# A change to a kernel

A Trainium2 kernel in raw Bass. Each change is traced through the code before it is run; then its result is given, and at the end why.

## The inputs

From the reference program:

~~~python
D_MODEL = 1024
BATCH = 1
SEQ = 256
DEPTH = 2
GRID_W = 64
CTX_LEN = 256
HEAD_DIM = 64
ROPE_THETA = 10000.0
NORM_EPS = 1e-6
Q_BLOCK = 128
NEG_INF = -1e30
ADA_CHUNKS = 6
NA_HEADS = 8
NA_WIN_H = 8
NA_WIN_W = 16
DIFF_HEADS = 4
DIFF_V_DIM = 2 * HEAD_DIM
GQA_Q_HEADS = 8
GQA_KV_HEADS = 2
GQA_GROUP = GQA_Q_HEADS // GQA_KV_HEADS
MLA_HEADS = 8
MLA_NOPE = 64
MLA_ROPE = 32
MLA_QK = MLA_NOPE + MLA_ROPE
MLA_V = 64
MLA_Q_RANK = 256
MLA_KV_RANK = 128
D_FF = 2816
N_EXPERTS = 8
TOP_K = 2
D_FF_EXPERT = 3584
MOE_BLOCK = 128
N_EVEN = (DEPTH + 1) // 2
N_ODD = DEPTH // 2
EVEN_COLS = (NA_HEADS * HEAD_DIM, NA_HEADS * HEAD_DIM, NA_HEADS * HEAD_DIM,
             DIFF_HEADS * 2 * HEAD_DIM, DIFF_HEADS * 2 * HEAD_DIM, DIFF_HEADS * DIFF_V_DIM)
ODD_COLS = (GQA_Q_HEADS * HEAD_DIM, GQA_KV_HEADS * HEAD_DIM, GQA_KV_HEADS * HEAD_DIM,
            MLA_Q_RANK, MLA_KV_RANK, MLA_ROPE)
EVEN_IN = sum(EVEN_COLS)
ODD_IN = sum(ODD_COLS)
~~~

The reference program's inputs, by name, type and shape:

~~~text
x: float32 [1, 256, 1024]
c: float32 [1, 1024]
ctx: float32 [1, 256, 1024]
c_ctx: float32 [1024]
ada_w: float32 [2, 1024, 6144]
ada_b: float32 [2, 6144]
norm1_g: float32 [2, 1024]
norm2_g: float32 [2, 1024]
ev_w_in: float32 [1, 1024, 3072]
ev_w_out: float32 [1, 1024, 1024]
na_q_g: float32 [1, 64]
na_k_g: float32 [1, 64]
na_rpb: float32 [1, 8, 15, 31]
diff_q_g: float32 [1, 64]
diff_k_g: float32 [1, 64]
diff_lq1: float32 [1, 64]
diff_lk1: float32 [1, 64]
diff_lq2: float32 [1, 64]
diff_lk2: float32 [1, 64]
diff_subln_g: float32 [1, 128]
ffn_w_gate: float32 [1, 1024, 2816]
ffn_w_up: float32 [1, 1024, 2816]
ffn_w_down: float32 [1, 2816, 1024]
od_w_in: float32 [1, 1024, 1184]
od_w_out: float32 [1, 1024, 1024]
gqa_q_g: float32 [1, 64]
gqa_k_g: float32 [1, 64]
mla_cq_g: float32 [1, 256]
mla_w_uq: float32 [1, 256, 768]
mla_ckv_g: float32 [1, 128]
mla_w_ukv: float32 [1, 128, 1024]
mla_q_g: float32 [1, 96]
mla_k_g: float32 [1, 96]
moe_router: float32 [1, 1024, 8]
moe_w1: float32 [1, 8, 1024, 3584]
moe_w3: float32 [1, 8, 1024, 3584]
moe_w2: float32 [1, 8, 3584, 1024]
~~~

## The kernel

This version passes the check below. Parts that the changes do not touch are left out, as marked.

~~~python
import math
from contextlib import ExitStack
import numpy as np
import concourse.bass as bass
from concourse import mybir
F32 = mybir.dt.float32
F32R = mybir.dt.float32r
I32 = mybir.dt.int32
ALU = mybir.AluOpType
ACT = mybir.ActivationFunctionType
AX = mybir.AxisListType
P = 128
D = 1024
KT = D // P
S_LAT = 256
S_ALL = 512
GRID_W = 64
HD = 64
NA_WIN_W = 16
# ... lines 20 to 23 left out
D_FF = 2816
FT = D_FF // P
# ... lines 26 to 34 left out
RING = 4
SLOT = 4096
MRING = 3
UNIT = SLOT // 2
# ... lines 39 to 44 stand in the diff
       ("diff_subln_g", 128), ("diff_lq1", 64), ("diff_lk1", 64), ("diff_lq2", 64), ("diff_lk2", 64)]
VEC_AT = {}
# ... lines 47 to 59 left out
def rope_table(dim, tile):
    pos = np.arange(tile * P, tile * P + P)
    half = dim // 4
# ... lines 63 to 70 left out
def shape_constants():
# ... lines 72 to 82 left out
    c0 = np.clip(col - NA_WIN_W // 2, 0, GRID_W - NA_WIN_W)
# ... lines 84 to 87 left out
class Chain:
    def __init__(self, eng, sem, reg=None, per=0):
        self.eng, self.sem, self.reg, self.per, self.n = eng, sem, reg, per, 0
    def after(self, ins):
        ins.then_inc(self.sem, 1)
        self.n += 1
        self.eng.wait_ge(self.sem, self.n if self.reg is None else self.reg * self.per + self.n)
def build_kernel(nc, a, out):
    with ExitStack() as ctx:
        def sb(name, shape, dt=F32):
            return ctx.enter_context(nc.sbuf_tensor(name, shape, dt))
        def sem(name):
            return ctx.enter_context(nc.semaphore(name))
# ... lines 101 to 107 stand in the diff
        adab = sb("adab", [P, 2, 48])
        ng = sb("ng", [P, 2, 2, KT])
        ada = sb("ada", [P, 2, 48, 2])
        amod = sb("amod", [P, 2, 2, KT, 2])
        ss = sb("ss", [P, 4, 8])
# ... lines 113 to 116 left out
        mx = sb("mx", [P, 64])
        nmx = sb("nmx", [P, 64])
        sums = sb("sums", [P, 64])
        rsum = sb("rsum", [P, 64])
        lamt = sb("lamt", [P, 8])
# ... lines 122 to 132 stand in the diff
        xgr = sb("xgr", [P, 2, KT, CAP], F32R)
        ytok = sb("ytok", [P, D])
        pgT = sb("pgT", [P, S_LAT])
        hidtok = sb("hidtok", [P, 2, QF * P])
        sg = sb("sg", [P, 2, QF * P])
        sel = sb("sel", [P, 2, CAP])
        gsel = sb("gsel", [P, 2, CAP])
        ps = [ctx.enter_context(nc.psum_tensor(f"ps{b}", [P, 512], F32)) for b in range(8)]
        def cv(name, lo=0, hi=None):
# ... lines 142 to 151 left out
        def area(o, *dims):
            n = int(np.prod(dims))
            v = work[:, o:o + n]
            if len(dims) == 2:
                v = v.rearrange("p (a b) -> p a b", b=dims[1])
            if len(dims) == 3:
                v = v.rearrange("p (a b c) -> p a b c", b=dims[1], c=dims[2])
            return v
# ... lines 160 to 166 stand in the diff
        KdT = area(4096, 8, S_ALL)
        Vc = area(8192, 4, 128)
        Vd = area(8704, 4, 512)
# ... lines 170 to 176 stand in the diff
            n = int(np.prod(dims))
            v = btf[:, 2 * D + o:2 * D + o + n]
# ... lines 179 to 187 left out
        sq = [scr[:, i, :] for i in range(4)]
        rt, rstd = scr[:, 4, :], scr[:, 5, :]
        tn = [scr[:, 6 + i, :] for i in range(3)]
        acc = scr[:, 2:6, :]
# ... lines 192 to 197 stand in the diff
        order += [("W0", 0), ("A0b", 0), ("A0b", 1), ("W0", 1), ("A0b", 2), ("W0", 2), ("A0b", 3), ("A0b", 4),
# ... lines 199 to 205 stand in the diff
        def slot_of(g):
            return g % RING
        def rslot(g):
            return ring3[:, :] if slot_of(g) == RING - 1 else ring012[:, slot_of(g), :]
        def slot3(g, w):
            return rslot(g).rearrange("p (a b) -> p a b", b=w)
        def loads_upto(g):
            return sum(2 if order[q][0] in ("F0", "U1") else 1 for q in range(slot_of(g), g + 1, RING))
# ... lines 214 to 218 left out
        s_ones = sem("ones_set")
        slot_full = [sem(f"slot_full{i}") for i in range(RING)]
# ... lines 221 to 223 left out
        ada_rd = sem("modulation_turns_taken")
        acc_st = sem("modulation_partial_steps")
# ... lines 226 to 232 stand in the diff
        p_step = sem("pool_step")
        a_step = sem("act_step")
        gain_rd = sem("gains_prepared")
        lam_in = sem("lambda_dots_ready")
        lam_ex = sem("lambda_exps_ready")
# ... lines 238 to 243 stand in the diff
                        ("done", "squared", "reduced", "root", "taken", "normed", "rotated", "turned", "stored")}
        att = {}
        for nm in ("A0", "A1"):
            att[nm] = {k: sem(f"att{nm}_{k}") for k in
                       ("score", "max", "exp", "mixed", "turned", "copied", "pv", "out", "osq", "ored",
                        "oroot", "otok", "oturned", "ostored")}
# ... lines 250 to 260 stand in the diff
        rt_mm = sem("router_logits_done")
        rt_sel = sem("router_choice_ready")
# ... lines 263 to 282 left out
        m_ya = sem("expert_sum_copied_by_act")
        m_yb = sem("expert_sum_copied_by_dve")
# ... lines 285 to 290 stand in the diff
        for j in range(8):
            released[at["A0b", j]] = (acc_rd, j + 1)
        for j in range(12):
            released[at["A1", j]] = (acc_rd, 8 + j + 1)
        for j in range(6):
            released[at["W0", j]] = (proj["L0"]["done"], 4 * j + 4)
        for j, n in enumerate((2, 6, 10)):
            released[at["W1", j]] = (proj["L1"]["done"], n)
        released[at["U1", 0]] = (proj["UQ"]["done"], 12)
        for nm in ("O0", "O1"):
# ... lines 301 to 309 stand in the diff
            return ap.rearrange("p (a b) -> p a b", b=b)
        units = {"L0": [], "L1": [], "UQ": []}
        nv = 0
        for j in range(6):
            for t in range(4):
                u = len(units["L0"])
                g = at["W0", j]
                un = dict(g=g, t=t, lhs=[hT[:, k, t * P:(t + 1) * P] for k in range(KT)],
                          w=[slot3(g, 512)[:, k, :] for k in range(KT)], width=512, bank=u % 4,
                          last=(t == 3), copies=[], groups=[])
                if j in (2, 5):
                    c0 = 0 if j == 2 else 512
# ... lines 322 to 335 left out
        for c, t in [(0, 0), (0, 1)] + [(1, t) for t in range(4)] + [(2, t) for t in range(4)]:
# ... lines 337 to 342 left out
            un = dict(g=g, t=t, lhs=[hT[:, k, t * P:(t + 1) * P] for k in range(KT)],
                      w=[wv[:, k, 0:width] for k in range(KT)], width=width, bank=b,
                      last=(t == (1 if c == 0 else 3)), copies=[], groups=[], sq=ps[b][:, 0:min(width, 512)])
# ... lines 346 to 350 left out
            elif c == 1:
# ... lines 352 to 359 left out
                if t < 2:
                    cq = tb[:, 256:512].unsqueeze(1)
                    un["groups"].append(dict(src=ps[b][:, 256:512].unsqueeze(1), sq=(256, 512), nh=1, hd=256,
                                             dst=cq, gain=vv("mla_cq_g"), outs=[cq], rope=None))
# ... lines 364 to 424 left out
        def att_plan(layer):
            items, pvs, groups = [], [], []
            tiles = range(4) if layer == 0 else range(2)
            for t in tiles:
# ... lines 429 to 431 left out
                for half in range(2):
                    gp = dict(t=t, half=half)
                    if layer == 0 and half == 0:
                        for h in range(8):
# ... lines 436 to 439 left out
                            pvs.append(dict(items=[len(items) - 1], nk=nk, ob=4 + len(pvs) % 2, dv=64,
                                            v=[V0[:, kt, h * 64:h * 64 + 64] for kt in kts],
                                            dst=O0[:, t, h * 64:h * 64 + 64]))
                    elif layer == 0:
                        for h in range(4):
                            for m in range(2):
                                rows = slice(64 * m, 64 * m + 64)
                                items.append(dict(q=QT0[2][rows, h, t * P:(t + 1) * P],
                                                  k=QT0[3][rows, h, k0:512], nk=nk, scale=1.0, bias=None))
                            pvs.append(dict(items=[len(items) - 2, len(items) - 1], nk=nk, ob=4 + len(pvs) % 2,
                                            dv=128, v=[V0[:, kt, 512 + h * 128:512 + h * 128 + 128] for kt in kts],
                                            dst=O0[:, t, 512 + h * 128:512 + h * 128 + 128]))
                    elif half == 0:
                        for h in range(8):
                            rows = slice(64 * (h % 2), 64 * (h % 2) + 64)
# ... lines 455 to 457 left out
                            pvs.append(dict(items=[len(items) - 1], nk=nk, ob=4 + len(pvs) % 2, dv=64,
                                            v=[Vc[:, kt, kv * 64:kv * 64 + 64] for kt in kts],
                                            dst=O1[:, t, h * 64:h * 64 + 64]))
                    else:
                        for h in range(8):
                            items.append(dict(q=QdT[0:MLA_QK, h, t * P:(t + 1) * P], k=KdT[0:MLA_QK, h, :], nk=nk,
                                              scale=float(MLA_QK) ** -0.5, bias=None))
                            pvs.append(dict(items=[len(items) - 1], nk=nk, ob=4 + len(pvs) % 2, dv=64,
                                            v=[Vd[:, kt, h * 64:h * 64 + 64] for kt in kts],
                                            dst=O1[:, t, 512 + h * 64:512 + h * 64 + 64]))
# ... lines 468 to 487 left out
        def _(sp):
            def load(g, dst, src, wait=True):
                if g >= RING and wait:
                    sp.wait_ge(*released[g - RING])
                sp.dma_start(dst, src).then_inc(slot_full[slot_of(g)], 16)
# ... lines 493 to 495 left out
            sp.dma_start(xT[:, :, 0:S_LAT], a["xT"].rearrange("(k p) n -> p k n", p=P)).then_inc(s_x, 16)
            sp.dma_start(xT[:, :, S_LAT:S_ALL], a["ctxT"].rearrange("(k p) n -> p k n", p=P)).then_inc(s_x, 16)
            square = {"A0a": (a["ada_w"][0], 0), "A0b": (a["ada_w"][0], 2048), "A1": (a["ada_w"][1], 0),
                      "W0": (a["ev_w_in"], 0), "O0": (a["ev_w_out"], 0), "W1": (a["od_w_in"], 0),
                      "O1": (a["od_w_out"], 0)}
            for g, (nm, j) in enumerate(order):
                if (nm, j) == ("W1", 2):
                    load(g, rslot(g)[:, 0:KT * 160].rearrange("p (a b) -> p a b", b=160), cols(a["od_w_in"], 1024, 160))
                elif nm in square:
                    w, c0 = square[nm]
                    load(g, slot3(g, 512), cols(w, c0 + 512 * j, 512))
                elif nm == "F0":
# ... lines 508 to 517 stand in the diff
            w13 = [a[n].rearrange("e (k p) (c n) -> e c p k n", p=P, n=QF * P) for n in ("moe_w1", "moe_w3")]
            w2 = a["moe_w2"].rearrange("e (c f p) n -> e c p f n", p=P, f=QF)
# ... lines 520 to 524 left out
            def expert_load(e, c, sem_, value):
                sp.wait_ge(sem_, value)
                dst, src = expert_chunk(e, c)
                sp.dma_start(dst, src).then_inc(mslot_full[c % MRING], 16)
# ... lines 529 to 540 left out
            sp.dma_start(out.rearrange("(k p) n -> p k n", p=P), xT[:, :, 0:S_LAT]).then_inc(s_out, 16)
            sp.wait_ge(s_out, 16)
        @block.gpsimd
        def _(pool):
            ch = Chain(pool, p_step)
# ... lines 546 to 554 left out
            def rotate(nm):
                s = proj[nm]
                for un in units[nm]:
                    if not un["groups"]:
                        continue
                    if un.get("assembled"):
                        pool.wait_ge(s["normed"], un["nth_assembled"])
                    else:
                        pool.wait_ge(s["taken"], un["x"] + 1)
                    for gr in un["groups"]:
                        nh, hd = gr["nh"], gr["hd"]
                        gb = gr["gain"].unsqueeze(1).to_broadcast([P, nh, hd])
                        if gr["rope"] is None:
                            for o in gr["outs"]:
                                ch.after(pool.tensor_tensor(o, gr["dst"], gb, ALU.mult))
                            continue
                        cos, sin, r0, rl = gr["rope"]
                        ch.after(pool.tensor_tensor(gr["dst"], gr["dst"], gb, ALU.mult))
                        q = rl // 4
                        x = gr["dst"][:, :, r0:r0 + rl]
                        va = ra[:, 0:nh * rl].rearrange("p (h d) -> p h d", d=rl)
                        vb = rb[:, 0:nh * rl].rearrange("p (h d) -> p h d", d=rl)
                        pool.tensor_tensor(va, x, cos.unsqueeze(1).to_broadcast([P, nh, rl]), ALU.mult)
                        x4 = x.rearrange("p h (a c q) -> p h a c q", a=2, c=2)
                        b4 = vb.rearrange("p h (a c q) -> p h a c q", a=2, c=2)
                        s4 = sin.rearrange("p (a c q) -> p a c q", a=2, c=2)
                        for c in range(2):
                            for ax in range(2):
                                ins = pool.tensor_tensor(b4[:, :, ax, c, :], x4[:, :, ax, 1 - c, :],
                                                         s4[:, ax, c, :].unsqueeze(1).to_broadcast([P, nh, q]), ALU.mult)
                        ch.after(ins)
# ... lines 586 to 593 stand in the diff
            act.dma_start(adab[:, :, :].rearrange("p a b -> p (a b)"), a["adab"]).then_inc(s_cst, 16)
            act.dma_start(ng[:, :, :, :].rearrange("p a b c -> p (a b c)"), a["ng"]).then_inc(s_cst, 16)
# ... lines 596 to 599 left out
            act.activation(scond[:, :], cond[:, :], ACT.Silu).then_inc(s_scond, 1)
            def root(nm, nt, summed=1):
                s = norm[nm]
                act.wait_ge(s["summed"], summed)
                act.activation(rt[:, 0:nt], ps[6][:, 0:nt], ACT.Sqrt, bias=eps[:, 0:1], scale=1.0 / D)\
                   .then_inc(s["root"], 1)
            def shift(nm, l, w, nt):
                s = norm[nm]
                n = 0
                for c in range(nt // S_LAT):
                    for k in range(KT):
                        n += 1
                        act.wait_ge(s["scaled"], n)
                        hv = hT[:, k, c * S_LAT:(c + 1) * S_LAT]
                        act.activation(hv, hv, ACT.Identity, bias=ada[:, l, 24 * w + k, c:c + 1])\
                           .then_inc(s["ready"], 1)
            def proj_act(nm):
                s = proj[nm]
                def squares(un):
                    v = un["v"]
                    if un.get("assembled"):
# ... lines 621 to 627 left out
                def root(un):
# ... lines 629 to 631 left out
                    for gr in un["groups"]:
                        ins = act.activation(rt8[:, v % 4, o:o + gr["nh"]], ss[:, v % 4, o:o + gr["nh"]], ACT.Sqrt,
                                             bias=eps[:, 0:1], scale=1.0 / gr["hd"])
                        o += gr["nh"]
                    ins.then_inc(s["root"], 1)
                def store(un):
                    v = un["v"]
                    act.wait_ge(s["turned"], v + 1)
                    bank = ps[4 + v % 2]
                    dst, rows = un["store"]
# ... lines 642 to 654 left out
            def att_act(nm):
                s, pl = att[nm], plans[nm]
                nst = 0
                for i in range(NSTEP[nm]):
                    if i < len(pl["items"]):
# ... lines 660 to 663 left out
                        act.activation(prob[i % 4][:, 0:it["nk"]], ps[i % 2][:, 0:it["nk"]], ACT.Exp,
                                       bias=nmx[:, i % 64:i % 64 + 1], scale=it["scale"],
                                       accum_out=sums[:, i % 64:i % 64 + 1]).then_inc(s["exp"], 1)
                    for j in pv_at(pl, i - 2):
# ... lines 668 to 671 left out
                        act.activation(probT[j % 2][:, 0:nk], ps[2 + j % 2][:, 0:nk], ACT.Copy).then_inc(s["copied"], 1)
                    for gp in closes(pl, i):
                        if gp["sub"]:
                            act.wait_ge(s["out"], gp["pv1"])
                            act.activation(sq[gp["e"] % 2], gp["otok"], ACT.Square).then_inc(s["osq"], 1)
# ... lines 677 to 686 left out
            for k in range(KT):
                if k >= 4:
                    act.wait_ge(norm["n00"]["summed"], k - 3)
                act.activation(sq[k % 4], xT[:, k, :], ACT.Square).then_inc(norm["n00"]["square"], 1)
            act.wait_ge(eps_set, 1)
            root("n00", S_ALL, KT)
            for j in range(4):
# ... lines 694 to 696 left out
                act.activation(adar[0:2, j % 2, :], ps[j % 2][0:2, :], ACT.Copy).then_inc(ada_row, 1)
            shift("n00", 0, 0, S_ALL)
            act.wait_ge(lam_in, 1)
            act.activation(lamt[:, 2:4], lamt[:, 0:2], ACT.Exp).then_inc(lam_ex, 1)
# ... lines 701 to 715 stand in the diff
            proj_act("UQ")
            att_act("A1")
            root("n11", S_LAT)
            shift("n11", 1, 1, S_LAT)
            for t in range(2):
                for hh in range(2):
                    act.wait_ge(tok_t, 2 * t + hh + 1)
                    act.activation(htok[:, t, hh * 512:(hh + 1) * 512], ps[2 * t + hh][:, :], ACT.Copy).then_inc(tok_rd, 1)
# ... lines 724 to 728 left out
            def tokens_high(n):
                for hh in range(2):
                    act.wait_ge(m_gat, hh + 1 if n is None else n * 2 + (hh + 1))
                    act.activation(xgr[:, 0, 4 * hh:4 * hh + 4, :], v3(ps[4 + hh][:, :], CAP), ACT.Copy)\
                       .then_inc(m_xh, 1)
            def sum_copy(n):
                act.wait_ge(m_pe, n * NU + URING)
                act.activation(ytok[:, 0:512], ps[0][:, :], ACT.Copy).then_inc(m_ya, 1)
            tokens_high(None)
            with act.Fori(0, total) as n:
                for h in range(NU):
# ... lines 740 to 756 left out
                    act.activation(whi[:, h % URING, :], mslot[(h // 2) % MRING][:, (h % 2) * UNIT:(h % 2 + 1) * UNIT],
                                   ACT.Copy).then_inc(m_hi, 1)
            sum_copy(total)
        @block.vector
        def _(dve):
            ch = Chain(dve, d_step)
# ... lines 763 to 766 left out
            dve.tensor_scalar(vv("diff_subln_g"), vv("diff_subln_g"), 1.0 - LAM_INIT, None, ALU.mult).then_inc(gain_rd, 1)
# ... lines 768 to 770 left out
            dve.tensor_reduce(lamt[:, 0:2], v3(dots[:, 0:128], 64), AX.X, ALU.add).then_inc(lam_in, 1)
            def lam_dve():
                dve.wait_ge(lam_ex, 1)
                ch.after(dve.tensor_tensor(lamt[:, 4:5], lamt[:, 3:4], lamt[:, 2:3], ALU.subtract))
                ch.after(dve.tensor_scalar(lamt[:, 5:6], lamt[:, 4:5], -LAM_INIT, None, ALU.add))
            def bias_dve():
                dve.wait_ge(s_bt, 16 * 16)
                btv = bt[:, :, :, :].rearrange("p h u c -> p (h u) c")
# ... lines 779 to 804 stand in the diff
                ch.after(dve.scalar_tensor_tensor(out=amod[:, l, w, :, 0:nc_], in0=ada[:, l, 24 * w + 8:24 * w + 16, 0:nc_],
                                                  scalar=1.0, in1=ng[:, w, l, :].unsqueeze(2).to_broadcast([P, KT, nc_]),
                                                  op0=ALU.add, op1=ALU.mult))
            def norm_dve(nm, l, w, nt):
                s = norm[nm]
                dve.wait_ge(s["root"], 1)
                ch.after(dve.reciprocal(rstd[:, 0:nt], rt[:, 0:nt]))
                for c in range(nt // S_LAT):
                    for k in range(KT):
                        tc = slice(c * S_LAT, (c + 1) * S_LAT)
                        dve.scalar_tensor_tensor(out=hT[:, k, tc], in0=xT[:, k, tc], scalar=amod[:, l, w, k, c:c + 1],
                                                 in1=rstd[:, tc], op0=ALU.mult, op1=ALU.mult).then_inc(s["scaled"], 1)
            def proj_dve(nm, between=lambda x: None):
                s, us = proj[nm], units[nm]
                def first(x, un):
                    if un["copies"]:
                        if un["groups"] and not un.get("assembled"):
# ... lines 822 to 826 left out
                        if un.get("assembled") or not un["groups"]:
                            ins.then_inc(s["taken"], 1)
                    if un["groups"]:
# ... lines 830 to 832 left out
                        for gr in un["groups"]:
                            lo, hi = gr["sq"]
# ... lines 835 to 848 left out
                        ins = dve.tensor_tensor(gr["dst"], gr["src"],
                                                rs8[:, v % 4, o:o + gr["nh"]].unsqueeze(2)
                                                .to_broadcast([P, gr["nh"], gr["hd"]]), ALU.mult)
# ... lines 852 to 875 left out
                            ch.after(dve.tensor_tensor(b3, b3, it["bias"], ALU.add))
# ... lines 877 to 899 left out
                            dve.tensor_copy(pv["dst"], o).then_inc(s["out"], 1)
                        else:
                            c = pv["items"][0] % 64
                            dve.tensor_scalar(pv["dst"], o, rsum[:, c:c + 1], None, ALU.mult).then_inc(s["out"], 1)
# ... lines 904 to 915 left out
            def out_dve(nm, l, nc_, after):
                s = outp[nm]
                nt = nc_ * S_LAT
                for d in range(KT):
# ... lines 920 to 933 left out
                    if d == KT - 1:
                        ins.then_inc(norm[after]["square"], 1)
# ... lines 936 to 938 left out
            dve.tensor_tensor(adam[:, 0:16, :], ps[7][:, 0:32].rearrange("p (m c) -> p m c", c=2),
                              adabm[:, 0:16].unsqueeze(2).to_broadcast([P, 16, 2]), ALU.add).then_inc(ada_rd, 1)
# ... lines 941 to 953 left out
            proj_dve("L0", between)
            acc_take(6, 40, 2)
            acc_take(7, 44, 2)
# ... lines 957 to 1006 stand in the diff
            mod(1, 1, 1)
            norm_dve("n10", 1, 0, S_ALL)
            proj_dve("L1")
            proj_dve("UQ")
# ... lines 1011 to 1030 left out
            dve.tensor_tensor(R(5), R(2), R(4), ALU.add).then_inc(rt_sel, 1)
            dve.tensor_tensor(ro[:, 7, 0, 0:2], col[1], col[0], ALU.subtract).then_inc(rt_ein, 1)
# ... lines 1033 to 1076 left out
            def add(n, i):
# ... lines 1078 to 1087 left out
            with dve.Fori(0, total) as n:
                for h in range(NU):
# ... lines 1090 to 1099 left out
                    if h % 4 == 2 and 0 <= j < 7:
                        dve.wait_ge(m_hh, n * 7 + (j + 1))
                        hs = slice(QF * j, QF * j + QF)
                        dve.tensor_tensor(hidr[:, 1, hs, :], v3(ps[2 + j % 2][:, :], CAP),
                                          hidr[:, 0, hs, :].bitcast(F32), ALU.subtract).then_inc(m_hl, 1)
                    if h == 9:
                        choose(gsel, n, gf).then_inc(m_gsel, 1)
                    if h == 17:
                        dve.wait_ge(m_pgt, n + 1)
                        dve.tensor_copy(pgT[:, :], ps[0][:, 0:S_LAT]).then_inc(m_pg, 1)
# ... lines 1110 to 1114 left out
                    dve.tensor_tensor(wlo[:, h % URING, :], mslot[(h // 2) % MRING][:, (h % 2) * UNIT:(h % 2 + 1) * UNIT],
                                      whi[:, h % URING, :].bitcast(F32), ALU.subtract).then_inc(m_lo, 1)
            sum_copy(total)
            for i in range(4):
# ... lines 1119 to 1126 stand in the diff
                pe.matmul(ps[6][:, 0:nt], ones[:, :], total[:, 0:nt], start=True, stop=True).then_inc(s["summed"], 1)
            def ada_first():
# ... lines 1129 to 1148 left out
            def ada_sum(n, par, nq, i=None):
                pe.wait_ge(acc_rd, n + 1 if i is None else i * 2 + (n + 1))
                for m in range(4):
                    for q in range(nq):
                        c = 2 * m + q
                        ins = pe.matmul(ps[6 + n % 2][:, c:c + 1], acc[:, 2 * par + q, m * P:(m + 1) * P], ones[:, 0:1],
                                        start=True, stop=True)
                ins.then_inc(sum_rd, 1)
# ... lines 1157 to 1241 left out
            for k in range(KT):
                pe.wait_ge(norm["n00"]["square"], k + 1)
                pe.matmul(ps[6][:, :], ones[:, :], sq[k % 4], start=(k == 0), stop=(k == KT - 1))\
                  .then_inc(norm["n00"]["summed"], 1)
# ... lines 1246 to 1251 left out
            proj_pe("L0", between)
            pe.wait_ge(take_rd, 8)
            pe.wait_ge(proj["L0"]["stored"], NV["L0"])
            pe.wait_ge(proj["L0"]["taken"], len(units["L0"]))
# ... lines 1256 to 1301 stand in the diff
            proj_pe("UQ")
            pe.wait_ge(proj["UQ"]["stored"], NV["UQ"])
            pe.wait_ge(proj["UQ"]["taken"], len(units["UQ"]))
            att_pe("A1", "UQ")
            out_pe("O1", "A1", S_LAT)
            norm_pe("n11", S_LAT, sq[0])
            pe.wait_ge(norm["n11"]["ready"], KT)
# ... lines 1309 to 1352 left out
            with pe.Fori(0, total) as n:
                for h in range(NU):
                    c, half = h // 2, h % 2
                    hi, lo = whi[:, h % URING, :], wlo[:, h % URING, :]
# ... lines 1357 to 1359 left out
                    if c < 14:
                        j, part = c // 2, c % 2
                        if part == 0 and half == 0 and j != 1:
                            pe.wait_ge(m_mul, n * 7 + (2 if j == 0 else j + 1))
                        bank = ps[4 + 2 * (j % 2) + part]
# ... lines 1365 to 1417 left out
    lo = GRID_W - NA_WIN_W
# ... lines 1419 to 1442 left out
~~~

## The check

Each version is built for the chip and then run in the instruction-level simulator with its race detector on. The run must end, and the outputs must be finite and agree with the reference within bounds. A version can fail by a data race, a semaphore race, a deadlock, NaN or inf, wrong values, a read of memory that it has not written, or a refusal by the build. The simulator fills memory that was never written with NaN and refuses most reads of bytes that still belong to an earlier tile. The race detector takes semaphore waits and drains, with what follows from them, as order. Queue order serves between TensorE's matmuls and transposes, except in the row-tile case below; on another engine it does not order a compute instruction's write after an earlier compute instruction's read, whatever the distance. It also counts as data races, when nothing orders them, two engines on one PSUM bank and 32-partition quadrant, reads included; two matmuls from different row tiles of one tiling mode into one bank and quadrant; and two Pool instructions in which different Q7 cores both read or both write the same 16 partitions, the cores being counted from each operand's start partition. A wait on an engine's compute instruction covers its earlier compute instructions. Most reads of SBUF or PSUM bytes last written under another tensor's name are refused, padding included.

## Change 1, to the kernel above

~~~diff
--- before.py
+++ after.py
@@ -39,6 +39,10 @@
 NU = 42
 URING = 3
 MCH = 21
+HALF_T = (12, 10)
+NUF = 4 * (FT // 2) + 4 * 8
+UF = 2
+FU = 1024
 QF = 4
 VEC = [("na_q_g", 64), ("na_k_g", 64), ("diff_q_g", 64), ("diff_k_g", 64), ("gqa_q_g", 64),
        ("gqa_k_g", 64), ("mla_cq_g", 256), ("mla_ckv_g", 128), ("mla_q_g", 96), ("mla_k_g", 96),
@@ -101,7 +105,6 @@
         xT = sb("xT", [P, KT, S_ALL])
         cst = sb("cst", [P, CST_N])
         vec = sb("vec", [P, VEC_N])
-        bt = sb("bt", [P, 8, 6, GRID_W])
         ones = sb("ones", [P, P])
         cond = sb("cond", [P, 16])
         scond = sb("scond", [P, 16])
@@ -122,11 +125,25 @@
         rtr = sb("rtr", [P, KT, NE])
         nit = sb("nit", [P, 1], I32)
         ring012 = sb("ring", [P, RING - 1, SLOT])
+        with ExitStack() as scope:
+            bt = scope.enter_context(nc.sbuf_tensor("bt", [P, 8, 6, GRID_W], F32))
+        with ExitStack() as scope:
+            fsa = scope.enter_context(nc.sbuf_tensor("fsa", [P, 3, FU], F32R))
+        etab = sb("etab", [P, 3 * FU])
         with ExitStack() as early:
             ring3 = early.enter_context(nc.sbuf_tensor("ring3", [P, SLOT], F32))
             work = early.enter_context(nc.sbuf_tensor("work", [P, 16384], F32))
             hT = early.enter_context(nc.sbuf_tensor("hT", [P, KT, S_ALL], F32))
             scr = early.enter_context(nc.sbuf_tensor("scr", [P, 11, 512], F32))
+        with ExitStack() as dense:
+            dense.enter_context(nc.sbuf_tensor("ring3_kept", [P, SLOT], F32))
+            hTl = dense.enter_context(nc.sbuf_tensor("hTl", [P, KT, S_ALL], F32R))
+            hidh = dense.enter_context(nc.sbuf_tensor("hidh", [P, HALF_T[0], S_ALL], F32R))
+            hidl = dense.enter_context(nc.sbuf_tensor("hidl", [P, HALF_T[0], S_ALL], F32R))
+            hTh = dense.enter_context(nc.sbuf_tensor("hTh", [P, KT, S_ALL], F32R))
+            dense.enter_context(nc.sbuf_tensor("scr_kept", [P, 6, 512], F32))
+            fsb = dense.enter_context(nc.sbuf_tensor("fsb", [P, FU], F32R))
+        assert 16384 == (KT + 2 * HALF_T[0]) * S_ALL
         whi = sb("whi", [P, URING, UNIT], F32R)
         wlo = sb("wlo", [P, URING, UNIT], F32R)
         hidr = sb("hidr", [P, 2, FTE, CAP], F32R)
@@ -160,7 +177,7 @@
         QT0 = [area(2048 * j, 4, S_ALL) for j in range(4)]
         V0 = area(8192, 4, 1024)
         O0 = area(12288, 4, 1024)
-        hid = area(0, FT, S_ALL)
+        hraw = area(4096, KT, S_ALL)
         QcT = area(0, 4, S_LAT)
         KcT = area(1024, 2, S_ALL)
         QdT = area(2048, 8, S_LAT)
@@ -170,7 +187,7 @@
         cqT = area(10752, 2, S_LAT)
         ckvT = area(11264, 1, S_ALL)[:, 0, :]
         O1 = area(12288, 2, 1024)
-        btf = bt[:, :, :, :].rearrange("p a b c -> p (a b c)")
+        btf = etab[:, :]
         htok = btf[:, 0:2 * D].rearrange("p (a b) -> p a b", b=D)
         NI = ROUNDS * NE + 1
         def tail(o, *dims):
@@ -192,6 +209,8 @@
         adar = scr[:, 6:8, :]
         ra, rb = scr[:, 9, :], scr[:, 10, :]
         prob = [scr[:, 2 + i, :] for i in range(4)]
+        hbuf = [scr[:, 8 + i, :] for i in range(2)]
+        uhi, ulo = [fsa[:, 0, :], fsa[:, 1, :]], [fsa[:, 2, :], fsb[:, :]]
         probT = [scr[:, 9 + i, :] for i in range(2)]
         kda = [scr[:, 2 + i, 0:384].rearrange("p (h d) -> p h d", d=MLA_QK) for i in range(2)]
         order = [("A0a", j) for j in range(4)]
@@ -199,7 +218,9 @@
                   ("W0", 3), ("A0b", 5), ("W0", 4), ("A0b", 6), ("A0b", 7), ("W0", 5), ("O0", 0), ("O0", 1)]
         for j in range(FT // 2):
             order += [("F0", j), ("A1", j)]
-        order += [("A1", FT // 2)] + [("D0", j) for j in range(8)]
+            if j == 5:
+                order += [("D0", q) for q in range(4)]
+        order += [("A1", FT // 2)] + [("D0", j) for j in range(4, 8)]
         order += [("W1", 0), ("W1", 1), ("W1", 2), ("U1", 0), ("O1", 0), ("O1", 1)]
         at = {nj: g for g, nj in enumerate(order)}
         PRE = len(order)
@@ -226,7 +247,6 @@
         acc_rd = sem("modulation_partials_ready")
         sum_rd = sem("modulation_sums_done")
         take_rd = sem("modulation_sums_taken")
-        dn_step = sem("down_squares_step")
         mslot_full = [sem(f"expert_slot_full{i}") for i in range(MRING)]
         s_scond = sem("silu_cond_ready")
         d_step = sem("dve_step")
@@ -238,6 +258,7 @@
         norm = {}
         for nm in ("n00", "n01", "n10", "n11"):
             norm[nm] = {k: sem(f"{nm}_{k}") for k in ("square", "summed", "root", "scaled", "ready")}
+        n01_low = sem("n01_low_parts_ready")
         proj = {}
         for nm in ("L0", "L1", "UQ"):
             proj[nm] = {k: sem(f"proj{nm}_{k}") for k in
@@ -250,11 +271,13 @@
         outp = {}
         for nm in ("O0", "O1"):
             outp[nm] = {k: sem(f"out{nm}_{k}") for k in ("done", "added")}
-        gu_mm = sem("ffn_gate_up_done")
+        f_hi = sem("ffn_unit_high_ready")
+        f_lo = sem("ffn_unit_low_ready")
+        f_used = sem("ffn_unit_used")
         silu_rd = sem("ffn_silu_ready")
-        hid_rd = sem("ffn_hidden_ready")
-        dn_mm = sem("ffn_down_done")
-        dn_half = sem("ffn_down_first_halves_done")
+        mul_rd = sem("ffn_hidden_multiplied")
+        f_hh = sem("ffn_hidden_high_ready")
+        f_hl = sem("ffn_hidden_low_ready")
         dn_add = sem("ffn_down_added")
         tok_t = sem("expert_tokens_turned")
         tok_rd = sem("expert_tokens_ready")
@@ -285,6 +308,33 @@
         m_sc = sem("expert_scattered")
         m_add = sem("expert_added")
         s_out = sem("output_stored")
+        def first_unit(nm, j):
+            if nm == "F0":
+                return 4 * j + (16 if j >= 6 else 0)
+            return 24 + 4 * j + (20 if j >= 4 else 0)
+        unit_src = []
+        gate_at, up_at, down_at = {}, {}, {}
+        for nm, js in (("F0", range(0, 6)), ("D0", range(0, 4)), ("F0", range(6, 11)), ("D0", range(4, 8))):
+            for j in js:
+                assert first_unit(nm, j) == len(unit_src)
+                for q in range(2):
+                    for z in range(2):
+                        cs = slice(q * P, (q + 1) * P)
+                        if nm == "F0":
+                            w = slot3(at[nm, j], 256)[:, KT * z:KT * (z + 1), cs]
+                            (gate_at, up_at)[z][len(unit_src)] = 2 * j + q
+                        else:
+                            n = HALF_T[j // 4] // 2
+                            w = slot3(at[nm, j], 256)[:, n * z:n * (z + 1), cs]
+                            if z == 1:
+                                down_at[len(unit_src)] = 2 * j + q
+                        unit_src.append((at[nm, j], w))
+        assert len(unit_src) == NUF
+        def kept(f):
+            return f if f < HALF_T[0] else f - HALF_T[0]
+        def unit_parts(u):
+            n = unit_src[u][1].shape[1] * P
+            return tuple(b[u % UF][:, 0:n].rearrange("p (k n) -> p k n", n=P) for b in (uhi, ulo))
         released = {}
         for j in range(4):
             released[at["A0a", j]] = (ada_used, j + 1)
@@ -301,9 +351,9 @@
             for j in range(2):
                 released[at[nm, j]] = (outp[nm]["done"], 4 * j + 4)
         for j in range(11):
-            released[at["F0", j]] = (gu_mm, 2 * j + 2)
+            released[at["F0", j]] = (f_lo, first_unit("F0", j) + 4)
         for j in range(8):
-            released[at["D0", j]] = (dn_mm, j + 1) if j % 2 else (dn_half, j // 2 + 1)
+            released[at["D0", j]] = (f_lo, first_unit("D0", j) + 4)
         def head_unit(kind, g, t, lhs, w, width, bank, **kw):
             return dict(kind=kind, g=g, t=t, lhs=lhs, w=w, width=width, bank=bank, **kw)
         def v3(ap, b):
@@ -508,10 +558,10 @@
                     load(g, slot3(g, 256)[:, 0:KT, :], cols(a["ffn_w_gate"], 256 * j, 256))
                     load(g, slot3(g, 256)[:, KT:2 * KT, :], cols(a["ffn_w_up"], 256 * j, 256), wait=False)
                 elif nm == "D0":
-                    dst = rslot(g)[:, 0:11 * 256].rearrange("p (f n) -> p f n", n=256)
-                    rows = slice((j % 2) * 11 * P, (j % 2 + 1) * 11 * P)
-                    load(g, dst, a["ffn_w_down"][rows, 256 * (j // 2):256 * (j // 2 + 1)]
-                         .rearrange("(f p) n -> p f n", p=P))
+                    r0 = (j // 4) * HALF_T[0] * P
+                    rows = slice(r0, r0 + HALF_T[j // 4] * P)
+                    load(g, slot3(g, 256)[:, 0:HALF_T[j // 4], :],
+                         a["ffn_w_down"][rows, 256 * (j % 4):256 * (j % 4 + 1)].rearrange("(f p) n -> p f n", p=P))
                 else:
                     load(g, uqw, a["mla_w_uq"].rearrange("(k p) n -> p k n", p=P))
                     load(g, ukvw, a["mla_w_ukv"], wait=False)
@@ -586,8 +636,13 @@
                         for o in gr["outs"]:
                             ch.after(pool.tensor_tensor(o[:, :, r0:r0 + rl], va, vb, ALU.add))
                     pool.sem_inc(s["rotated"], 1)
-            for nm in ("L0", "L1", "UQ"):
-                rotate(nm)
+            rotate("L0")
+            for f in range(FT):
+                pool.wait_ge(f_hh, f + 1)
+                pool.tensor_tensor(hidl[:, kept(f), :], hbuf[f % 2], hidh[:, kept(f), :].bitcast(F32), ALU.subtract)\
+                    .then_inc(f_hl, 1)
+            rotate("L1")
+            rotate("UQ")
         @block.scalar
         def _(act):
             ch = Chain(act, a_step)
@@ -701,15 +756,35 @@
             act.wait_ge(gain_rd, 1)
             proj_act("L0")
             att_act("A0")
+            def unit_high(u):
+                g, w = unit_src[u]
+                if u % 4 == 0:
+                    act.wait_ge(slot_full[slot_of(g)], 16 * loads_upto(g))
+                if u >= UF:
+                    act.wait_ge(f_used, u - UF + 1)
+                act.activation(unit_parts(u)[0], w, ACT.Copy).then_inc(f_hi, 1)
+            for u in range(UF):
+                unit_high(u)
             root("n01", S_ALL)
-            shift("n01", 0, 1, S_ALL)
-            with act.Fori(0, 5) as i:
-                for j in range(4):
-                    act.wait_ge(gu_mm, i * 4 + (j + 1))
-                    act.activation(sq[j % 2], ps[2 * (j % 2)][:, :], ACT.Silu).then_inc(silu_rd, 1)
-            for j in range(2):
-                act.wait_ge(gu_mm, 20 + j + 1)
-                act.activation(sq[j % 2], ps[2 * (j % 2)][:, :], ACT.Silu).then_inc(silu_rd, 1)
+            for k in range(KT):
+                for c in range(2):
+                    tc = slice(c * S_LAT, (c + 1) * S_LAT)
+                    act.wait_ge(norm["n01"]["scaled"], 2 * k + c + 1)
+                    act.activation(hTh[:, k, tc], hraw[:, k, tc], ACT.Identity, bias=ada[:, 0, 24 + k, c:c + 1])\
+                       .then_inc(norm["n01"]["ready"], 1)
+            for u in range(UF, NUF + UF + 1):
+                if u - UF - 1 in up_at:
+                    f = up_at[u - UF - 1]
+                    act.wait_ge(mul_rd, 2 + f + 1)
+                    act.activation(hidh[:, kept(f), :], hbuf[f % 2], ACT.Copy).then_inc(f_hh, 1)
+                if u < NUF:
+                    unit_high(u)
+                if u - UF in gate_at:
+                    f = gate_at[u - UF]
+                    act.wait_ge(f_used, u - UF + 1)
+                    if f >= 2:
+                        act.wait_ge(mul_rd, 2 + f - 1)
+                    act.activation(sq[f % 2], ps[2 * (f % 2)][:, :], ACT.Silu).then_inc(silu_rd, 1)
             root("n10", S_ALL)
             shift("n10", 1, 0, S_ALL)
             proj_act("L1")
@@ -779,26 +854,24 @@
                 ch.after(dve.tensor_tensor(btv, btv, cv("mask").unsqueeze(1).to_broadcast([P, 48, GRID_W]), ALU.add))
             adam = ada[:, :, :, :].rearrange("p l m c -> p (l m) c")
             adabm = adab[:, :, :].rearrange("p l m -> p (l m)")
-            def at_turn(i, per, v):
-                return v if i is None else i * per + v
-            def acc_step(g, par, nq, k, q, base, i=None, fills=1):
+            def acc_step(g, par, nq, k, q, base):
                 if k == 0 and q == 0:
-                    dve.wait_ge(slot_full[slot_of(g)], at_turn(i, 16 * fills, 16 * loads_upto(g)))
+                    dve.wait_ge(slot_full[slot_of(g)], 16 * loads_upto(g))
                 w = slot3(g, 512)[:, k, :]
                 d = acc[:, 2 * par + q, :]
                 col = scond[:, 2 * k + q:2 * k + q + 1]
                 if k == 0:
                     ins = dve.tensor_scalar(d, w, col, None, ALU.mult)
                 else:
-                    dve.wait_ge(acc_st, at_turn(i, 2 * nq * (KT - 1), base + nq * (k - 1) + q + 1))
+                    dve.wait_ge(acc_st, base + nq * (k - 1) + q + 1)
                     ins = dve.scalar_tensor_tensor(out=d, in0=w, scalar=col, in1=d, op0=ALU.mult, op1=ALU.add)
                 if k < KT - 1:
                     ins.then_inc(acc_st, 1)
                 elif q == nq - 1:
                     ins.then_inc(acc_rd, 1)
-            def acc_take(n, m, nq, i=None):
-                dve.wait_ge(sum_rd, at_turn(i, 2, n + 1))
-                ms = slice(m, m + 4) if i is None else bass.ds(i * 8 + m, 4)
+            def acc_take(n, m, nq):
+                dve.wait_ge(sum_rd, n + 1)
+                ms = slice(m, m + 4)
                 dve.tensor_tensor(adam[:, ms, 0:nq], ps[6 + n % 2][:, 0:8].rearrange("p (m c) -> p m c", c=2)[:, :, 0:nq],
                                   adabm[:, ms].unsqueeze(2).to_broadcast([P, 4, nq]), ALU.add).then_inc(take_rd, 1)
             def mod(l, w, nc_=2):
@@ -957,50 +1030,75 @@
             dve.wait_ge(take_rd, 8)
             mod(0, 1)
             att_dve("A0")
+            def unit_low(u):
+                hi, lo = unit_parts(u)
+                dve.wait_ge(f_hi, u + 1)
+                dve.tensor_tensor(lo, unit_src[u][1], hi.bitcast(F32), ALU.subtract).then_inc(f_lo, 1)
+            for u in range(UF):
+                unit_low(u)
             out_dve("O0", 0, 2, "n01")
-            norm_dve("n01", 0, 1, S_ALL)
-            dve.sem_inc(hid_rd, 2)
-            hidf = hid.rearrange("p f n -> p (f n)")
-            def ffn_dve(i, c0, js, nq, base):
-                for j in js:
-                    for q in range(2):
-                        t = 2 * j + q
-                        dve.wait_ge(silu_rd, at_turn(i, 4, 2 * c0 + t + 1))
-                        o = (2 * c0 + t) * S_ALL
-                        hv = hidf[:, o:o + S_ALL] if i is None else hidf[:, bass.ds(i * (4 * S_ALL) + o, S_ALL)]
-                        dve.tensor_tensor(hv, sq[q], ps[2 * q + 1][:, :], ALU.mult).then_inc(hid_rd, 1)
-                        if q == 0:
-                            for k in range(KT):
-                                for z in range(nq):
-                                    acc_step(at["A1", c0 + j], 1, nq, k, z, base + nq * (KT - 1) * j, i)
-                    acc_take(8 + c0 + j, 48 + 4 * (c0 + j), nq, i)
+            dve.wait_ge(norm["n01"]["root"], 1)
+            ch.after(dve.reciprocal(rstd, rt))
+            for n in range(2 * KT + 2):
+                if n < 2 * KT:
+                    k, c = n // 2, n % 2
+                    tc = slice(c * S_LAT, (c + 1) * S_LAT)
+                    dve.scalar_tensor_tensor(out=hraw[:, k, tc], in0=xT[:, k, tc], scalar=amod[:, 0, 1, k, c:c + 1],
+                                             in1=rstd[:, tc], op0=ALU.mult, op1=ALU.mult)\
+                        .then_inc(norm["n01"]["scaled"], 1)
+                if n >= 2:
+                    k, c = (n - 2) // 2, n % 2
+                    tc = slice(c * S_LAT, (c + 1) * S_LAT)
+                    dve.wait_ge(norm["n01"]["ready"], n - 1)
+                    dve.scalar_tensor_tensor(out=hTl[:, k, tc], in0=hraw[:, k, tc], scalar=ada[:, 0, 24 + k, c:c + 1],
+                                             in1=hTh[:, k, tc].bitcast(F32), op0=ALU.add, op1=ALU.subtract)\
+                        .then_inc(n01_low, 1)
+            dve.sem_inc(mul_rd, 2)
+            chunk_at = {first_unit("F0", c): c for c in range(FT // 2)}
+            chunk_at[first_unit("D0", 4)] = FT // 2
             st0 = 8 * 2 * (KT - 1)
-            with dve.Fori(0, 2) as i:
-                ffn_dve(i, 0, range(2), 2, st0)
-            st0 += 4 * 2 * (KT - 1)
-            with dve.Fori(0, 3) as i:
-                ffn_dve(i, 4, range(2), 1, st0)
-            st0 += 6 * (KT - 1)
-            ffn_dve(None, 10, range(1), 1, st0)
-            for k in range(KT):
-                acc_step(at["A1", 11], 1, 1, k, 0, st0 + KT - 1)
-            dve.memset(sq[2], 0.0)
-            dve.sem_inc(dn_add, 4)
-            with dve.Fori(0, 2) as i:
-                sch = Chain(dve, dn_step, i, 8)
-                for j in range(4):
-                    dve.wait_ge(dn_mm, i * 4 + (j + 1))
+            for u in range(UF, NUF + UF + 1):
+                if u - UF - 1 in up_at:
+                    f = up_at[u - UF - 1]
+                    dve.wait_ge(silu_rd, f + 1)
+                    dve.wait_ge(f_used, u - UF)
+                    if f >= 2:
+                        dve.wait_ge(f_hl, f - 1)
+                    dve.tensor_tensor(hbuf[f % 2], sq[f % 2], ps[2 * (f % 2) + 1][:, :], ALU.mult).then_inc(mul_rd, 1)
+                if u - UF - 1 in down_at:
+                    n = down_at[u - UF - 1]
+                    d = n % KT
+                    dve.wait_ge(f_used, u - UF)
                     for c in range(2):
-                        xv = xT[:, :, :].rearrange("p k n -> p (k n)")[:, bass.ds(i * (4 * S_ALL) + (j * S_ALL + c * S_LAT), S_LAT)]
-                        gv = ada[:, 0, :, :].rearrange("p m c -> p (m c)")[:, bass.ds(i * 8 + (2 * (40 + j) + c), 1)]
-                        ins = dve.scalar_tensor_tensor(out=xv, in0=ps[j][:, c * S_LAT:(c + 1) * S_LAT], scalar=gv,
-                                                       in1=xv, op0=ALU.mult, op1=ALU.add)
+                        tc = slice(c * S_LAT, (c + 1) * S_LAT)
+                        ins = dve.scalar_tensor_tensor(out=xT[:, d, tc], in0=ps[4 + n % 2][:, tc],
+                                                       scalar=ada[:, 0, 40 + d, c:c + 1], in1=xT[:, d, tc],
+                                                       op0=ALU.mult, op1=ALU.add)
                     ins.then_inc(dn_add, 1)
-                    dve.wait_ge(dn_add, i * 4 + (j + 1 + 4))
-                    xv = xT[:, :, :].rearrange("p k n -> p (k n)")[:, bass.ds(i * (4 * S_ALL) + j * S_ALL, S_ALL)]
-                    sch.after(dve.tensor_tensor(sq[3], xv, xv, ALU.mult))
-                    sch.after(dve.tensor_tensor(sq[2], sq[2], sq[3], ALU.add))
-            dve.sem_inc(norm["n10"]["square"], 1)
+                    if n >= KT:
+                        dve.wait_ge(dn_add, n + 1)
+                        x = xT[:, d, :]
+                        ch.after(dve.tensor_tensor(sq[1 if d else 0], x, x, ALU.mult))
+                        if d:
+                            ins = dve.tensor_tensor(sq[0], sq[0], sq[1], ALU.add)
+                            if d == KT - 1:
+                                ins.then_inc(norm["n10"]["square"], 1)
+                            else:
+                                ch.after(ins)
+                if u < NUF:
+                    unit_low(u)
+                v = u - UF
+                c = chunk_at.get(v - v % 4)
+                if c is not None:
+                    nq = 2 if c < 4 else 1
+                    if v % 4 == 0 and c >= 2:
+                        acc_take(8 + c - 2, 48 + 4 * (c - 2), 2 if c - 2 < 4 else 1)
+                    for k in (2 * (v % 4), 2 * (v % 4) + 1):
+                        for z in range(nq):
+                            acc_step(at["A1", c], c % 2, nq, k, z, st0)
+                    if v % 4 == 3:
+                        st0 += nq * (KT - 1)
+            acc_take(18, 88, 1)
             acc_take(19, 92, 1)
             dve.wait_ge(take_rd, 20)
             mod(1, 0)
@@ -1119,8 +1217,8 @@
                 add(total, i)
         @block.tensor
         def _(pe):
-            def arrived(g, i=None, times=1):
-                pe.wait_ge(slot_full[slot_of(g)], 16 * loads_upto(g) if i is None else i * (16 * times) + 16 * loads_upto(g))
+            def arrived(g):
+                pe.wait_ge(slot_full[slot_of(g)], 16 * loads_upto(g))
             def norm_pe(nm, nt, total):
                 s = norm[nm]
                 pe.wait_ge(s["square"], 1)
@@ -1256,46 +1354,54 @@
             att_pe("A0", "L0")
             out_pe("O0", "A0", S_ALL)
             norm_pe("n01", S_ALL, sq[0])
-            pe.wait_ge(norm["n01"]["ready"], 2 * KT)
+            def split3(bank, wh, wl, xh, xl, first, last):
+                pe.matmul(bank, wh, xh, start=first, stop=False)
+                pe.matmul(bank, wl, xh, start=False, stop=False)
+                return pe.matmul(bank, wh, xl, start=False, stop=last)
             def gate_up(c, nq, i=None):
-                g = at["F0", c]
-                arrived(g, i, times=2)
-                w = slot3(g, 256)
                 for q in range(2):
                     f = 2 * c + q
-                    pe.wait_ge(hid_rd, f + 1 if i is None else i * 4 + (f + 1))
-                    for part in range(2):
+                    pe.wait_ge(mul_rd, f + 1 if i is None else i * 4 + (f + 1))
+                    for z in range(2):
+                        u = first_unit("F0", c) + 2 * q + z
+                        pe.wait_ge(f_lo, u + 1 if i is None else i * 8 + (u + 1))
+                        wh, wl = unit_parts(u)
                         for k in range(KT):
-                            ins = pe.matmul(ps[2 * q + part][:, :], w[:, part * KT + k, q * P:(q + 1) * P], hT[:, k, :],
-                                            start=(k == 0), stop=(k == KT - 1))
-                    ins.then_inc(gu_mm, 1)
-                ada_sum(8 + c, 1, nq, i)
+                            ins = split3(ps[2 * q + z][:, :], wh[:, k, :], wl[:, k, :], hTh[:, k, :], hTl[:, k, :],
+                                         k == 0, k == KT - 1)
+                        ins.then_inc(f_used, 1)
+                ada_sum(8 + c, c % 2, nq, i)
+            def down(half):
+                f0, nf = half * HALF_T[0], HALF_T[half]
+                for j in range(4 * half, 4 * half + 4):
+                    for q in range(2):
+                        n = 2 * j + q
+                        if n >= 2:
+                            pe.wait_ge(dn_add, n - 1)
+                        for z in range(2):
+                            u = first_unit("D0", j) + 2 * q + z
+                            pe.wait_ge(f_lo, u + 1)
+                            pe.wait_ge(f_hl, f0 + (z + 1) * nf // 2)
+                            wh, wl = unit_parts(u)
+                            for k in range(nf // 2):
+                                fk = z * nf // 2 + k
+                                ins = split3(ps[4 + n % 2][:, :], wh[:, k, :], wl[:, k, :], hidh[:, fk, :],
+                                             hidl[:, fk, :], fk == 0, fk == nf - 1)
+                            ins.then_inc(f_used, 1)
+            pe.wait_ge(n01_low, 2 * KT)
             with pe.Fori(0, 2) as i:
                 for j in range(2):
                     gate_up(j, 2, i)
-            with pe.Fori(0, 3) as i:
+            for c in (4, 5):
+                gate_up(c, 1)
+            down(0)
+            with pe.Fori(0, 2) as i:
                 for j in range(2):
-                    gate_up(4 + j, 1, i)
+                    gate_up(6 + j, 1, i)
             gate_up(10, 1)
-            pe.wait_ge(hid_rd, FT + 2)
-            with pe.Fori(0, 2) as i:
-                for j in range(4):
-                    g = at["D0", j]
-                    arrived(g, i)
-                    w = rslot(g)[:, 0:11 * 256].rearrange("p (f n) -> p f n", n=256)
-                    for q in range(2):
-                        d = 2 * (j // 2) + q
-                        if j % 2 == 0:
-                            pe.wait_ge(dn_add, i * 4 + (d + 1))
-                        for f in range(11):
-                            ins = pe.matmul(ps[d][:, :], w[:, f, q * P:(q + 1) * P], hid[:, 11 * (j % 2) + f, :],
-                                            start=(j % 2 == 0 and f == 0), stop=(j % 2 == 1 and f == 10))
-                        if j % 2 == 1:
-                            ins.then_inc(dn_mm, 1)
-                    if j % 2 == 0:
-                        ins.then_inc(dn_half, 1)
+            down(1)
             ada_sum(19, 1, 1)
-            norm_pe("n10", S_ALL, sq[2])
+            norm_pe("n10", S_ALL, sq[0])
             proj_pe("L1")
             pe.wait_ge(proj["L1"]["stored"], NV["L1"])
             pe.wait_ge(proj["L1"]["taken"], len(units["L1"]))
~~~

### Trace

1. Hunks in order.
- Constants: `HALF_T`, `NUF` = 4*11+32 = 76, `UF` = 2, `FU` = 1024.
- `bt` loses its own space; `bt`, `fsa` and `etab` are opened one after another in closed scopes.
- `dense` lays `hTl`, `hidh`, `hidl`, `hTh` and `fsb` over `early`.
- `hid` becomes `hraw`; `btf` views `etab`; `hbuf`, `uhi`, `ulo` are new.
- `order` moves D0 0..3 after F0 5.
- Semaphores `gu_mm`, `hid_rd`, `dn_mm`, `dn_half`, `dn_step` go; `f_hi`, `f_lo`, `f_used`, `mul_rd`, `f_hh`, `f_hl`, `n01_low` come.
- Unit tables, releases and D0 load shapes change.
- Pool makes `hidl` between L0 and L1.
- ACT makes high parts, `hTh`, silu and `hidh`.
- DVE makes low parts, `hTl`, products, down sums and modulation turns; `acc_step` and `acc_take` lose `i`.
- PE runs `split3`, `gate_up`, `down`; n10 now sums from `sq[0]`.

2. Space. `bt` is 8*6*64 = 3072 words, `fsa` 3*1024, `etab` 3072: equal, so nothing grows. `dense` is 4096+4096+6144+6144+4096+3072+1024 = 28672 words, inside `early`'s 4096+16384+4096+5632 = 30208. `fsb` falls on `scr` 6 and 7, `hTh` on `hT`.

3. Does `fsa` overwrite a bias still being read? ACT writes `uhi` after `att_act("A0")`. Its exps come after DVE's maxima, which follow `dve.tensor_tensor(b3, b3, it["bias"], ALU.add)`. The middle waits are left out, but the printed dataflow puts the biases first.

4. `hraw` is work 4096..8192, under `hidh` tiles 0..7. First `hidh` write: ACT at u = 4 after `act.wait_ge(mul_rd, 2 + f + 1)`, and that product follows DVE's last `hraw` read in its queue. DVE's increment on the product, covering its earlier instructions, closes it.

5. Unit numbers. F0 5 is 20..23, D0 0..3 are 24..39, F0 6 starts at 40, F0 10 at 56, D0 4 at 24+16+20 = 60, D0 7 ends at 75. The asserts agree. D0 parts are 6*128 = 768 and 5*128 = 640 words, within 1024.

6. Ring loads. F0 2 waits on F0 0 (`f_lo` 4); D0 0 on F0 4 (`f_lo` 20); D0 3 on A1 5 (`acc_rd` 14, reached at DVE u = 25, needed at unit 36); F0 6 on D0 0 (`f_lo` 28). D0 4 waits on A1 9 (u = 57, needed at 60); D0 7 on A1 11 (u = 65, needed at 72). No cycle.

7. Unit buffers. ACT writes `uhi[u % 2]` after `f_used` >= u-1, so unit u-2 is spent. DVE writes `ulo` after `f_hi` u+1, which inherits that wait.

8. Does the product loop stall? At u = 4 DVE takes f = 0 (up unit 1): it needs `silu_rd` 1, issued by ACT at u = 2, and `f_used` 2. ACT at u = 4 waits `mul_rd` 3, then makes unit 4. PE f = 2 waits `mul_rd` 3, so f = 0 has been multiplied. In the middle, f = 11 is multiplied at u = 26; PE unit 25 wants `f_hl` 12, and ACT copies `hidh` before `unit_high(26)`, which needs only `f_used` 25. It proceeds.

9. `Fori` on PE: each trip is 8 units and 4 `f`, matching `i * 8` and `i * 4`; parity of u, bank and `c % 2` repeats. `ada_sum` adds `i * 2`. Correct.

10. Reuse of `hidh`: f = 12 is written at u = 44, after `unit_high(43)` waited `f_used` 42, beyond the last `down(0)` unit 39. Pool writes `hidl` after `f_hh`. `hbuf[f % 2]` is rewritten after `f_hl` f-1, which covers both readers of f-2.

11. Down phase: bank 4+n%2 is rewritten after `dn_add` n-1. n = 8 reads `xT` written at n = 0; PE's `dn_add` wait then `f_used` orders it. `sq[1]` is rewritten behind `ch.after(ins)`.

12. Modulation turns. `acc` pair c%2 is `scr` 2,3 or 4,5. DVE takes turn 8+c-2 before refilling for c >= 2. `rstd` (`scr` 5) was last read by steps that ACT's `ready` count covers. The `acc_st` base grows by `nq * (KT - 1)`, as counted.

13. Which turns remain after the loop? c = 11 (v = 60) takes 8+11-2 = 17. No later chunk exists, so 18 and 19 are taken after u = 78, by `acc_take(18, 88, 1)` and `acc_take(19, 92, 1)`. The removed `ffn_dve(None, 10, ...)` took turn 18 before `square` was incremented.

14. Turn 18's bank is `ps[6 + n % 2]` = `ps[6]`; turn 19's is `ps[7]`. `norm_pe("n10", S_ALL, sq[0])` writes `ps[6][:, 0:nt]`, all 512 columns, after only `pe.wait_ge(s["square"], 1)`. DVE gives that increment at d = 7, n = 15, `down_at` unit 75, u = 78: before `acc_take(18)` in its program.

15. Can another wait on PE cover the read? Before `norm_pe` stands `ada_sum(19, 1, 1)`, waiting `acc_rd` 20, reached at v = 63 (u = 65), long before. `dn_add` reaches PE only as n-1 = 14 in `down(1)`. The matmul follows the wait directly. `take_rd` is not waited on there. DVE's `sum_rd` 19 orders the earlier `ada_sum(18)` before the read, not the read before the norm matmul.

16. So DVE's read of `ps[6][:, 0:8]` and PE's norm write are unordered in one bank, all quadrants, at overlapping columns. The Trainium skill's PSUM page says the hardware does not arbitrate such accesses and that they must be semaphore-guarded by bank and quadrant. Modulation columns 88..91 could also take norm sums. `acc_take(19)` on `ps[7]` has no such writer nearby.

17. Forecast: the pipelined units, aliases and loads close. The missing order between `acc_take(18, 88, 1)` and the n10 norm matmul holds on every schedule as an absent wait, so a data race on `ps[6]` is expected to be reported, ahead of any wrong value.

Verdict before the run: it fails with a data race (chance of passing: 4 in 100).

### Result

The version failed with a data race.

~~~text
PsumBankConflict: PSUM bank conflict (core 0): PE WRITE(ps6) and the earlier DVE READ(ps6) both use PSUM bank 6, partitions 0-31, and nothing orders them: the earlier instruction is DVE instruction #891 and engine PE is only synchronized with DVE instructions through #890.
Prior Instruction I-4110 : DVE TensorTensor wait:S[modulation_sums_done]>=19 out=[dt.float32@ada_set+176:[[192, 128], [2, 4]]] in=[dt.float32@ps6_set:[[512, 128], [2, 4]], dt.float32@adab_set+88:[[96, 128], [1, 4]]] op=AluOpType.add  update:S[modulation_sums_taken]++1
Current Instruction I-7766 :  PE Matmult wait:S[n10_square]>=1 out=[dt.float32@ps6_set:[[512, 128], [1, 512]]] in=[dt.float32@scr_set:[[5632, 128], [1, 512]], dt.float32@ones_set:[[128, 128], [1, 128]]] start_tensor_calc=True stop_tensor_calc=True tile_size=(128, 128) tile_position=(0, 0)  update:S[n10_summed]++1
~~~

## Trying a fix

Steps 14 to 16 found it: DVE #891 is `acc_take(18, 88, 1)` reading `ps[6]`, while the n10 matmul waits only for `n10_square` 1, given by #890. PE needs a `take_rd` wait, placed after `ada_sum(19, 1, 1)`, which turn 19 itself needs.

~~~diff
--- before.py
+++ after.py
@@ -1402,4 +1402,5 @@
             down(1)
             ada_sum(19, 1, 1)
+            pe.wait_ge(take_rd, 20)
             norm_pe("n10", S_ALL, sq[0])
             proj_pe("L1")
~~~

`take_rd` 20 is the final count, so both reads, on `ps[6]` and `ps[7]`, precede the norm matmul. DVE needs only `sum_rd` 19 and 20 to reach it, and PE has issued both sums before the wait, so no cycle forms. With all 20 increments counted, none is left to race. The remaining risk is a fault behind this one, in the later reuse of the aliased bytes of `etab`, `work` or `scr`, partly in lines left out. Chance of passing: 83 in 100.

The patched version passed the check.

The run confirms that the wait orders the n10 norm matmul after turn 18's read, and that no later reuse of `etab`, `work` or `scr` fails the check; the patched version was not run on a chip. It is a cure. It gives up the overlap with turn 19's take, since `take_rd` 19 would already cover `ps[6]`. Moving DVE's `square` increment behind the takes and its own `take_rd` wait should mend it too (not run).

## Why change 1 failed

The deciding rule, that two engines on one bank and quadrant need an order between them, stands in the message and in the Trainium skill's PSUM page. In the kernel before the change, `ffn_dve(None, 10, range(1), 1, st0)` took turn 18 ahead of later DVE compute that DVE itself waited for (`sch.after`) before the `square` increment, so PE's existing wait covered the read.

On a chip, by that page, overlap raises a collision error and mostly gives the reader wrong data; no chip run is shown (not run).

The trace in hindsight. Steps 13 to 15 decided it, and they hold. Step 1 misreads one detail: only `bt` and `fsa` are opened in closed scopes, while `etab` is opened by `sb` in the outer one and stays allocated; nothing later in the trace turned on it. Step 3 rested on left-out waits in the attention code, as it said. The patched version adds only one wait on PE and passes, so the alias, ring, unit-buffer and down-sum doubts of steps 3 to 12 raised no check failure; whether the chip agrees is not run.

To carry over. When a loop is restructured so that a PSUM access moves later, check that it is still covered by the semaphore increment that lets another engine use that bank and quadrant, or that the other engine waits for the access in another way. Turns left over after the loop need this check too.
